# A change to a kernel

A Trainium2 kernel in Tile. Each change is traced through the code before it is run; then its result is given, and at the end why.

## The inputs

From the reference program:

~~~python
D_MODEL = 1024
BATCH = 1
SEQ = 256
DEPTH = 2
WINDOWS = (128, 512, 2048)
DILATIONS = (1, 4, 16)
N_GROUPS = 3
HEADS_PER_GROUP = 8
HEAD_DIM = 128
N_ATTN_HEADS = N_GROUPS * HEADS_PER_GROUP
ATTN_OUT_WIDTH = HEADS_PER_GROUP * HEAD_DIM
QKV_WIDTH = N_GROUPS * 3 * HEADS_PER_GROUP * HEAD_DIM
NUM_BUCKETS = 32
MAX_DISTANCE = 2048
LRU_WIDTH = D_MODEL
LRU_BLOCKS = 4
LRU_BLOCK_WIDTH = LRU_WIDTH // LRU_BLOCKS
LRU_CONV_WIDTH = 4
LRU_C = 8.0
D_FF = 3 * D_MODEL
FFN_CONV_WIDTH = 3
RMS_EPS = 1e-6
NEG_INF = -1e30
N_ATTN_LAYERS = (DEPTH + 1) // 2
N_LRU_LAYERS = DEPTH // 2
DEPTH_2 = 1
CTX_LEN = 256
GRID_W = 64
N_HEADS_GDN = 4
N_HEADS_RET = 4
W_GDN = N_HEADS_GDN * HEAD_DIM
W_RET = N_HEADS_RET * HEAD_DIM
MIX_WIDTH = W_GDN + W_RET
IN_COLS = 4 * W_GDN + 4 * N_HEADS_GDN + 4 * W_RET
CONV_K = 5
CHUNK = 64
D_FF_2 = ((8 * D_MODEL + 3 * 256 - 1) // (3 * 256)) * 256
ROPE_THETA = 10000.0
ROPE_SEQ_PAIRS = 16
ROPE_ROW_PAIRS = 24
ROPE_COL_PAIRS = 24
NORM_EPS = 1e-6
def setup_inputs(seed=0):
    out = dict(first_inputs(seed))
    for name, value in second_inputs(seed + 1).items():
        if name != "x":
            out[name + "_2"] = value
    return out
def setup_inputs(seed=0):
    import zlib
    import numpy as np
    out = dict(_drawn_inputs(seed))
    spreads = {}
    factors = {'lru_ga_b': 8.0,
     'lru_gx_b': 8.0,
     'ada_b_2': 3.05,
     'norm_mix_g_2': 3.425,
     'norm_ffn_g_2': 3.069,
     'gdn_a_log_2': 3.271,
     'gdn_norm_g_2': 8.0,
     'ret_norm_g_2': 6.952}
    for name, (base, spread) in spreads.items():
        noise = np.random.default_rng([zlib.crc32(name.encode()), seed]).standard_normal(out[name].shape)
        drawn = base * np.exp(spread * noise) if base else spread * noise
        out[name] = jnp.asarray(drawn.astype(out[name].dtype))
    for name, factor in factors.items():
        out[name] = (out[name] * factor).astype(out[name].dtype)
    return out
~~~

## The kernel

This version passes the check below. Parts that the changes do not touch are left out, as marked.

~~~python
from contextlib import ExitStack
import numpy as np
import concourse.bass as bass
# ... lines 4 to 9 stand in the diff
PSUM = bass.MemoryType.PSUM
DRAM = bass.MemoryType.DRAM
SEQ = 256
KT = 8
HEADS = 8
NH = 4
# ... lines 16 to 21 left out
SX = 32.0
# ... lines 23 to 27 left out
QSCALE = 128 ** -0.5
TS = (slice(0, 128), slice(128, 256))
# ... lines 30 to 45 left out
class K:
    def __init__(self, tc, ctx, d):
# ... lines 48 to 51 left out
        self.wf = pool("wf", 5)
        self.ws = pool("ws", 10)
        self.act = pool("act", 1)
        self.row = pool("row", 2)
        self.ps = pool("ps", 1, space=PSUM)
# ... lines 57 to 60 left out
        nc.sync.dma_start(self.vec, d["vec"])
        self.ident = self.const.tile([128, 128], F32, name="ident")
        nc.sync.dma_start(self.ident, d["ident"])
        self.one = self.const.tile([128, 1], F32, name="one")
# ... lines 65 to 73 stand in the diff
        while self.credit[name] > 0 and q:
            try:
                self.credit[name] -= next(q[0])
            except StopIteration:
                q.pop(0)
    def v(self, name, i=0, n=None):
        o, m = VEC[name]
        return self.vec[:, o + i:o + i + (m - i if n is None else n)]
    def split(self, hi, lo, src, scale):
        nc = self.nc
        nc.scalar.activation(hi, src, AF.Copy, scale=scale)
        nc.vector.scalar_tensor_tensor(lo, src, scale, hi, op0=ALU.mult, op1=ALU.subtract)
# ... lines 86 to 89 left out
            f = self.wf.tile([128, CH], F32, name="wf")
            nc.sync.dma_start(f, src[:, c:c + CH])
            hi = self.ws.tile([128, CH], F16, name="wh")
# ... lines 93 to 97 left out
        f = self.wf.tile([128, CH], F32, name="wf")
# ... lines 99 to 102 left out
        (sh, sl), (mh, ml) = st, mv
        nc.tensor.matmul(acc, sh, mh, start=start, stop=False, skip_group_check=True)
        nc.tensor.matmul(acc, sh, ml, start=False, stop=False, skip_group_check=True)
        nc.tensor.matmul(acc, sl, mh, start=False, stop=stop, skip_group_check=True)
    def mm(self, acc, st, mv, start=True, stop=True):
        self.nc.tensor.matmul(acc, st, mv, start=start, stop=stop, skip_group_check=True)
    def tile_fm(self, acc, chunk, h, start=True):
# ... lines 110 to 112 left out
    def spread(self, col, out=None):
        n = col.shape[-1]
        bc = self.ps.tile([128, n, 128], F32, name="stat") if out is None else out
# ... lines 116 to 118 left out
    def rstd(self, st, n):
        nc = self.nc
        m = st.shape[-1]
        s = self.row.tile([128, 8], F32, name="std")
        nc.scalar.activation(s[:, :m], st, AF.Sqrt, scale=1.0 / n, bias=self.eps)
        r = self.row.tile([128, 8], F32, name="rstd")
        nc.vector.reciprocal(r[:, :m], s[:, :m])
        return r[:, :m]
    def sumsq(self, src, scale=1.0):
# ... lines 128 to 134 stand in the diff
            yield st
    def pre_norm(self, gain, shift=None, src=None, dst=None):
        nc = self.nc
        src = self.x if src is None else src
        for st in self.sumsq(src if callable(src) else lambda k: src[:, k]):
            pass
        r = self.spread(self.rstd(st, 1024))
        if dst is None:
            dst = self.act.tile([128, 2, KT, SEQ], F16, name="h")
        hh, hl = dst[:, 0], dst[:, 1]
        for k in range(KT):
            t = self.row.tile([128, SEQ], F32, name="hn", bufs=3)
# ... lines 147 to 151 left out
    def lazy_norm(self, gain, shift=None):
        nc = self.nc
        h = self.act.tile([128, 2, KT, SEQ], F16, name="h")
        gs = self.row.tile([128, KT], F32, name="gs")
        nc.vector.tensor_scalar(gs, gain, SX, None, op0=ALU.mult)
# ... lines 157 to 165 left out
    def accs(self):
        return [self.ps.tile([128, 2, SEQ], F32, name=f"acc{i}") for i in range(4)]
    def post_norm(self, accs, gain, scale):
        nc = self.nc
        gs = self.row.tile([128, KT], F32, name="gs")
        nc.vector.tensor_scalar(gs, gain, scale, None, op0=ALU.mult)
# ... lines 172 to 182 left out
    def project_out(self, accs, src, mv, order=range(KT), fill=None):
# ... lines 184 to 192 left out
    def attention(self):
        nc, tc, d = self.nc, self.tc, self.d
        with ExitStack() as ctx:
            sb = ctx.enter_context(tc.tile_pool(name="at", bufs=2))
            one = ctx.enter_context(tc.tile_pool(name="at1", bufs=1))
            dr = ctx.enter_context(tc.tile_pool(name="atd", bufs=1, space=DRAM))
# ... lines 199 to 227 left out
    def bias_table(self, one, dr):
# ... lines 229 to 234 left out
        rows = dr.tile([24, 384], F32, name="rows")
# ... lines 236 to 242 left out
    def head_bias(self, sb, rows, h):
        tab = sb.tile([128, 3, 256], F32, name="tab")
        src = bass.AP(tensor=rows.tensor, offset=rows.offset + h * 384, ap=[[1, 128], [8 * 384, 3], [1, 256]])
# ... lines 246 to 248 left out
    def head(self, h, s, sb, hx, tab, vv, oh, ol):
# ... lines 250 to 264 left out
        sc = QSCALE / (SX * SX)
        a = slice(None)
        p0 = self.ps.tile([128, 3, 128], F32, name="acc0")
        for g in range(3):
            self.mm3(p0[:, g], pair(q, a, g, TS[0]), pair(k, a, g, TS[0]), g == 0, g == 2)
        nc.vector.scalar_tensor_tensor(lg0, p0, sc, rev(0, 3, 128), op0=ALU.mult, op1=ALU.add)
# ... lines 271 to 274 left out
        p2 = self.ps.tile([128, 256], F32, name="acc2")
# ... lines 276 to 278 left out
        for i, lg in enumerate((lg0, lg1)):
# ... lines 280 to 294 left out
        po = self.ps.tile([128, SEQ], F32, name="acc3")
# ... lines 296 to 300 left out
    def ffn(self, nff, src, h, evac, sp, accs, fill=0.0, tail=4):
# ... lines 302 to 320 left out
    def conv_ffn(self, layer):
        nc, tc, d = self.nc, self.tc, self.d
        with ExitStack() as ctx:
            sb = ctx.enter_context(tc.tile_pool(name="ff", bufs=2))
# ... lines 325 to 331 left out
            def evac(j, u):
                gv = sb.tile([128, 2, SEQ], F32, name="gv")
# ... lines 334 to 336 left out
                for s in range(2):
                    w = s * 24 + j
                    nc.scalar.activation(gv[:, s], u[:, s], AF.Identity, scale=cw[:, 2, w:w + 1],
                                         bias=cb[:, w:w + 1])
# ... lines 341 to 343 left out
                ge = sb.tile([128, SEQ], F32, name="ge")
# ... lines 345 to 368 left out
    def lru(self):
        nc, tc, d = self.nc, self.tc, self.d
        with ExitStack() as ctx:
            sb = ctx.enter_context(tc.tile_pool(name="lr", bufs=2))
            one = ctx.enter_context(tc.tile_pool(name="lr1", bufs=1))
# ... lines 374 to 387 left out
            ge = one.tile([128, KT, SEQ], F32, name="lge")
# ... lines 389 to 404 left out
            for half in range(2):
                us, qs = [], []
                for m in range(half * 4, half * 4 + 4):
# ... lines 408 to 413 left out
                    for w in range(2):
# ... lines 415 to 419 left out
                        nc.scalar.activation(t, acc, AF.Tanh, scale=0.5, bias=hb[:, w * 8 + m:w * 8 + m + 1])
                        th.append(t)
                    u = sb.tile([128, SEQ], F32, name="lu", bufs=4)
                    nc.scalar.activation(u, th[0], AF.Tanh, scale=m2[:, m:m + 1], bias=m2[:, m:m + 1])
                    nc.vector.scalar_tensor_tensor(hs[:, m], th[1], 1.0, xb[:, m], op0=ALU.add, op1=ALU.mult)
                    rc = sb.tile([128, SEQ], F32, name="rc")
                    nc.vector.tensor_scalar(rc, u, 1.0, None, op0=ALU.add)
                    nc.vector.reciprocal(rc, rc)
# ... lines 428 to 435 stand in the diff
                    u, q = us[i], qs[i]
                    nc.scalar.activation(q, q, AF.Sqrt)
                    nc.vector.tensor_tensor(q, q, hs[:, m], op=ALU.mult)
                    nc.vector.tensor_tensor_scan(hs[:, m], u, q, 0.0, op0=ALU.mult, op1=ALU.add)
                    nc.vector.tensor_tensor(hs[:, m], hs[:, m], ge[:, m], op=ALU.mult)
# ... lines 441 to 452 left out
        raw = self.wf.tile([128, CH], F32, name="wf")
        nc.sync.dma_start(raw, self.d[name].to_broadcast([128, CH]))
        cs = pool.tile([128, CH], F32, name="s" + name)
        nc.scalar.activation(cs, raw, AF.Tanh, scale=0.5)
        nc.vector.scalar_tensor_tensor(cs, cs, 1.0, raw, op0=ALU.add, op1=ALU.mult)
        return cs
    def ada_blocks(self, blocks, pairs, pool):
        nc = self.nc
        junk = pool.tile([128, CH], F16, name="junk", bufs=1)
        for b in blocks:
            w = self.wf.tile([128, CH], F32, name="wf")
# ... lines 464 to 467 left out
            yield float(len(pairs))
        s = slice(blocks[0], blocks[-1] + 1)
        for _, dst in pairs:
            nc.vector.tensor_tensor(dst[:, s], dst[:, s], self.v("adab", blocks[0], len(blocks)), op=ALU.add)
    def setup2(self):
        nc, d, c = self.nc, self.d, self.const
        self.mod = c.tile([128, 48], F32, name="mod")
# ... lines 475 to 487 stand in the diff
        nc.vector.tensor_scalar(self.cw2, self.v("cw2").rearrange("p (a b) -> p a b", a=5), INV, None, op0=ALU.mult)
        self.coef = c.tile([128, 8], F32, name="coef")
        nc.scalar.activation(self.coef, self.v("alog"), AF.Exp)
        nc.vector.tensor_scalar(self.coef[:, 0:4], self.coef[:, 0:4], -1.0, None, op0=ALU.mult)
        self.lg = c.tile([128, 8], F32, name="lg")
        lp = self.log1p_exp(self.v("rdl"), 8)
        nc.vector.tensor_scalar(self.lg, self.v("rdl"), 0.0, None, op0=ALU.min)
        nc.vector.tensor_tensor(self.lg, self.lg, lp, op=ALU.subtract)
        self.S = c.tile([128, 8, 128], F32, name="S")
        self.R = c.tile([128, 2, NH, 128], F32, name="R")
    def group(self, name):
        src = self.d["w_in"][["q", "k", "v", "z", "rq", "rk", "rv", "rg"].index(name)]
        return self.weights(src[:, 0:2 * CH]) + self.weights(src[:, 2 * CH:])
# ... lines 501 to 508 stand in the diff
            o = (k % 2) * 512 + i * 128
            self.mm3(acc, pair(chunks[k // 2], slice(None), slice(o, o + 128)), pair(h, slice(None), k),
                     k == 0, k == KT - 1)
        return acc
    def group_tm(self, chunks, h, t):
        acc = self.bank([128, 512])
# ... lines 515 to 519 left out
    def conv_group(self, name, gi, h, norm, extra=1.0):
        nc = self.nc
        dst = self.s1.tile([128, NH, SEQ], F32, name="gk" if name == "k" else "gv")
        chunks = self.group(name)
        for i in range(NH):
            acc = self.group_fm(chunks, h, i)
            w = gi * 4 + i
            o = dst[:, i]
            nc.scalar.activation(o, acc, AF.Copy, scale=self.cw2[:, 2, w:w + 1])
            for s, j in ((slice(2, 256), slice(0, 254)), (slice(1, 256), slice(0, 255)),
                         (slice(0, 255), slice(1, 256)), (slice(0, 254), slice(2, 256))):
                tap = 2 + j.start - s.start
                nc.vector.scalar_tensor_tensor(o[:, s], acc[:, j], self.cw2[:, tap, w:w + 1], o[:, s],
                                               op0=ALU.mult, op1=ALU.add)
            th = self.row.tile([128, SEQ], F32, name="th")
            nc.scalar.activation(th, o, AF.Tanh, scale=0.5)
            nc.vector.scalar_tensor_tensor(o, th, 1.0, o, op0=ALU.add, op1=ALU.mult)
            yield 2.7
# ... lines 538 to 544 stand in the diff
            r = self.rstd(st, 4)
            yield 1.8
            for i in range(0, NH, 2):
                bc = self.spread(r[:, i * 2:i * 2 + 4], self.up.tile([128, 4, 128], F32, name="u"))
                nc.vector.scalar_tensor_tensor(dst[:, i:i + 2], dst[:, i:i + 2], 0.5 * extra,
                                               bc.rearrange("p (a b) -> p a b", a=2), op0=ALU.mult, op1=ALU.mult)
                yield 1.0
        return dst
    def token_major(self, src, name, scale=1.0):
        nc = self.nc
        dst = self.s2.tile([128, 2, NH, 128], F32, name="t" + name)
# ... lines 556 to 562 left out
    def gates(self, h):
# ... lines 564 to 572 left out
        beta = self.s1.tile([128, 2, 8], F32, name="beta")
        nc.scalar.activation(beta, p[:, :, 8:16], AF.Tanh, scale=0.5 * INV)
        nc.vector.tensor_scalar(beta, beta, 0.5, 0.5, op0=ALU.mult, op1=ALU.add)
        yield 1.6
        lp = self.log1p_exp(xa.rearrange("p a b -> p (a b)"), 16)
        gs = self.s1.tile([128, 2, 8], F32, name="gs")
        nc.vector.scalar_tensor_tensor(gs.rearrange("p a b -> p (a b)"), xa.rearrange("p a b -> p (a b)"), 0.0, lp,
                                       op0=ALU.max, op1=ALU.add)
        for t in range(2):
# ... lines 582 to 709 stand in the diff
            for dd in range(2):
                t = step if dd == 0 else 1 - step
                c = t * 2 + dd
                el, ek, sc = sm[:, c, 1, 4:8], sm[:, c, 2, 0:4], sm[:, c, 2, 4:8]
                S = self.S[:, dd * 4:dd * 4 + 4]
                zero = not lat and step == 0
                be = beta[:, t, dd * 4:dd * 4 + 4]
# ... lines 717 to 723 stand in the diff
                        self.mm(p[:, i], k[:, i, TS[t]], S[:, i], i == 0, True)
                    z = self.tmp()
                    for i in range(NH):
# ... lines 727 to 752 stand in the diff
                    if zero:
                        nc.scalar.activation(S, p, AF.Copy)
                    else:
# ... lines 756 to 762 stand in the diff
        pos = self.s0.tile([128, 2, 2], F32, name="rpos")
        nc.sync.dma_start(pos, self.d["rpos"])
        ch = self.group("rk")
# ... lines 766 to 773 left out
            a = self.s0.tile([128, NH, 128], F32, name="e1")
# ... lines 775 to 786 left out
        for dd in range(2):
            p = self.up.tile([128, NH, 128], F32, name="u")
            for t in range(2):
                e = self.s0.tile([128, 4], F32, name="rz")
                nc.vector.tensor_scalar(e, self.lg[:, dd * 4:dd * 4 + 4], pos[:, dd, t:t + 1], None, op0=ALU.mult)
                nc.scalar.activation(e, e, AF.Exp)
                kz = self.s0.tile([128, NH, 128], F32, name="z")
                nc.vector.tensor_tensor(kz, rk[:, t], b3(e), op=ALU.mult)
                for i in range(NH):
                    self.mm(p[:, i], kz[:, i], rv[:, t, i], t == 0 and i == 0, t == 1)
                yield 1.0
            nc.scalar.activation(self.R[:, dd], p, AF.Copy)
    def ret_tables(self):
        nc, s3 = self.nc, self.s3
        dist = s3.tile([128, 4, 384], F32, name="qe")
        nc.sync.dma_start(dist, self.d["dist"])
        self.rrow = s3.tile([128, 2, SEQ], F32, name="rrow")
        nc.sync.dma_start(self.rrow, self.d["rrow"])
        self.decay = s3.tile([128, NH, 384], F32, name="decay")
        for i in range(NH):
            e = [self.tmq().rearrange("p a b -> p (a b)")[:, 0:384] for _ in range(2)]
            for dd in range(2):
                nc.scalar.activation(e[dd], dist[:, dd], AF.Exp, scale=self.lg[:, dd * 4 + i:dd * 4 + i + 1])
                nc.gpsimd.tensor_tensor(e[dd], e[dd], dist[:, 2 + dd], op=ALU.mult)
            nc.gpsimd.tensor_tensor(self.decay[:, i], e[0], e[1], op=ALU.add)
            yield 0.1
    def rope_fm(self, name, h, scale):
        nc, side = self.nc, self.s3
        ch = self.group(name)
        dst = side.tile([128, NH, SEQ], F32, name="l" + name)
        if not hasattr(self, "ropel"):
            self.ropel = side.tile([128, 2, SEQ], F32, name="ropel")
            nc.sync.dma_start(self.ropel, self.d["rope_lat"])
        for i in range(NH):
            acc = self.group_fm(ch, h, i)
            sw = self.row.tile([128, SEQ], F32, name="hn", bufs=3)
            nc.scalar.activation(sw[0:64], acc[64:128], AF.Copy, scale=INV * scale)
            nc.scalar.activation(sw[64:128], acc[0:64], AF.Copy, scale=INV * scale)
            nc.vector.scalar_tensor_tensor(dst[:, i], acc, INV * scale, self.ropel[:, 0], op0=ALU.mult, op1=ALU.mult)
            nc.vector.tensor_tensor(sw, sw, self.ropel[:, 1], op=ALU.mult)
            nc.vector.tensor_tensor(dst[:, i], dst[:, i], sw, op=ALU.add)
            yield 2.7
        return dst
# ... lines 830 to 836 stand in the diff
            nc.vector.scalar_tensor_tensor(dst[:, i], dst[:, i], 1.0, acc, op0=ALU.add, op1=ALU.mult)
            yield 2.7
        return dst
    def retention(self, h, ys):
        nc, side = self.nc, self.s3
        rq = yield from self.rope_fm("rq", h, 1.0)
        rk = yield from self.rope_fm("rk", h, QSCALE)
        ch = self.group("rv")
        rv = side.tile([128, 2, NH, 128], F32, name="rv")
        for t in range(2):
            acc = self.group_tm(ch, h, t)
# ... lines 848 to 854 stand in the diff
                self.mm(s[:, t], rk[:, i, TS[t]], rq[:, i], t == 0, True)
            pt = self.tmq().rearrange("p (t a) b -> p t (a b)", t=2)
            nc.vector.tensor_tensor(pt[:, 0], s[:, 0], self.decay[:, i, 128:384], op=ALU.mult)
            nc.vector.tensor_tensor(pt[:, 1], s[:, 1], self.decay[:, i, 0:256], op=ALU.mult)
            o = self.bank([128, SEQ])
# ... lines 860 to 879 stand in the diff
            nc.vector.scalar_tensor_tensor(oc[:, i], oc[:, i], self.hg[:, 1:2], sg[:, i], op0=ALU.mult, op1=ALU.mult)
            yield 0.9
        self.finish(st, oc, ys, 4)
        yield 2.0
    def finish(self, st, oc, ys, base):
# ... lines 885 to 891 left out
    def gdn_out(self, sz, ys):
        nc, side = self.nc, self.s3
        st = self.ps.tile([128, 8], F32, name="stat")
        oc = self.s2.tile([128, NH, SEQ], F32, name="y")
        for t in range(2):
            sq = self.tmp().rearrange("p a b -> p (a b)")
            nc.scalar.activation(sq, self.o[t].rearrange("p a b -> p (a b)"), AF.Square)
            for i in range(NH):
                c = i * 2 + t
                self.mm(st[:, c:c + 1], sq[:, i * 128:i * 128 + 128], self.one, t == 0 and i == 0, True)
            nc.vector.scalar_tensor_tensor(oc[:, :, TS[t]], self.o[t], self.hg[:, 0:1], sz[:, :, TS[t]],
                                           op0=ALU.mult, op1=ALU.mult)
        self.finish(st, oc, ys, 0)
    def lat_mod(self, shift, scale, gain, dst):
        nc = self.nc
        nc.vector.scalar_tensor_tensor(dst, scale, 1.0, gain, op0=ALU.add, op1=ALU.mult)
        return dst, shift
    def ctx_norm(self):
        nc = self.nc
        gs, sh = self.lat_mod(self.cmod[:, 0:8], self.cmod[:, 8:16], self.v("nmg"), self.cgs)
        hc = self.s1.tile([128, 2, KT, SEQ], F16, name="hc")
        def src(k):
# ... lines 914 to 916 left out
        self.pre_norm(gs, sh, src=src, dst=hc)
        self.hc = (hc[:, 0], hc[:, 1])
        yield 4.0
    def ctx_early(self):
        h = self.hc
        self.cb = yield from self.gates(h)
# ... lines 923 to 928 stand in the diff
                next(gen)
            except StopIteration as e:
                return e.value
    def first_block(self, todo):
        tc = self.tc
        if self.second:
            self.s1 = self.ctx.enter_context(tc.tile_pool(name="s1", bufs=1))
# ... lines 936 to 947 left out
        if self.second:
            self.s2 = self.ctx2.enter_context(tc.tile_pool(name="s2", bufs=1))
# ... lines 950 to 952 left out
        self.fill(1e9)
    def block2(self):
        nc, tc, d = self.nc, self.tc, self.d
        self.s3 = self.ctx2.enter_context(tc.tile_pool(name="s3", bufs=1))
        tables = self.ret_tables()
        gs, sh = self.lat_mod(self.mod[:, 0:8], self.mod[:, 8:16], self.v("nmg"), self.cgs)
# ... lines 959 to 975 stand in the diff
        self.gate_add(accs, self.mod[:, 16:24], INV)
        self.ctx2.close()
        with ExitStack() as ctx:
            sb = ctx.enter_context(tc.tile_pool(name="f2", bufs=2))
            self.ffp = ctx.enter_context(tc.tile_pool(name="f2p", bufs=6))
            gs, sh = self.lat_mod(self.mod[:, 24:32], self.mod[:, 32:40], self.v("nfg"), self.cgs)
            h = self.pre_norm(gs, sh)
# ... lines 983 to 999 left out
    def gate_add(self, accs, gate, scale):
        nc = self.nc
        gs = self.row.tile([128, KT], F32, name="gs")
        nc.vector.tensor_scalar(gs, gate, scale, None, op0=ALU.mult)
        for m in range(KT):
            nc.vector.scalar_tensor_tensor(self.x[:, m], accs[m // 2][:, m % 2], gs[:, m:m + 1], self.x[:, m],
                                           op0=ALU.mult, op1=ALU.add)
# ... lines 1007 to 1016 stand in the diff
    if k.second:
        k.setup2()
    k.first_block(todo)
    if k.second:
        k.block2()
    k.store(out)
def t5_bucket(dist):
    max_exact = 16
    dd = np.maximum(dist, 1).astype(np.float64)
# ... lines 1026 to 1035 left out
def constants():
# ... lines 1037 to 1039 left out
    for g in range(3):
        for u in range(384):
            dist = u - 127
            if dist >= 0 and dist % DILATIONS[g] == 0 and dist <= WINDOWS[g]:
                hot[t5_bucket(np.array(dist)), g, u] = 1.0
            else:
                hot[32, g, u] = -1e30
# ... lines 1047 to 1059 stand in the diff
    c["rope_lat"] = np.stack([np.concatenate([cos, cos], 1).T, np.concatenate([-sin, sin], 1).T], axis=1)
    cos, sin = rope_angles(i, np.zeros(256), np.zeros(256))
    t = np.stack([np.concatenate([cos, cos], 1), np.concatenate([sin, sin], 1)], axis=1)
    c["rope_ctx"] = t.reshape(2, 128, 2, 128).transpose(1, 0, 2, 3)
    c["rpos"] = np.stack([255 - i, i]).reshape(2, 2, 128).transpose(2, 0, 1)
    dist = np.arange(384)[None, :] - np.arange(128)[:, None] - 128
    c["dist"] = np.stack([np.maximum(dist, 0), np.maximum(-dist, 0), dist >= 0, dist <= 0], axis=1)
    c["rrow"] = np.broadcast_to(np.stack([i + 1, 256 - i])[None], (128, 2, 256))
    return c
def cols(a, n):
    return np.ascontiguousarray(np.asarray(a).reshape(-1, n, 128).transpose(2, 0, 1).reshape(128, -1))
def ktiles(w):
    k, n = w.shape
    return w.reshape(k // 128, 128, n).transpose(1, 0, 2)
def layout(i):
    i = {k: np.asarray(v) for k, v in i.items()}
    d = constants()
    d["x"] = ktiles(i["x"][0].T)
    d["ctx"] = ktiles(i["ctx_2"][0].T)
# ... lines 1079 to 1094 left out
    blocks = np.empty((4, 6, 128, 3072), np.float32)
# ... lines 1096 to 1132 left out
~~~

## The check

Each version is built for the chip and then run in the instruction-level simulator with its race detector on. The run must end, and the outputs must be finite and agree with the reference within bounds. A version can fail by a data race, a semaphore race, a deadlock, NaN or inf, wrong values, a read of memory that it has not written, or a refusal by the build. The simulator fills memory that was never written with NaN and refuses most reads of bytes that still belong to an earlier tile. Tile gives a tile its slot at its first write; tiles of one tag take their slots in the order in which the code first writes them, while other ready work may be reordered; a deadlock over slots is found when the kernel is built. The race detector takes semaphore waits and drains, with what follows from them, as order. Queue order serves between TensorE's matmuls and transposes, except in the row-tile case below; on another engine it does not order a compute instruction's write after an earlier compute instruction's read, whatever the distance. It also counts as data races, when nothing orders them, two engines on one PSUM bank and 32-partition quadrant, reads included; two matmuls from different row tiles of one tiling mode into one bank and quadrant; and two Pool instructions in which different Q7 cores both read or both write the same 16 partitions, the cores being counted from each operand's start partition. A wait on an engine's compute instruction covers its earlier compute instructions. Most reads of SBUF or PSUM bytes last written under another tensor's name are refused, padding included.

## Change 1, to the kernel above

~~~diff
--- before.py
+++ after.py
@@ -4,6 +4,7 @@
 from concourse import mybir
 F32 = mybir.dt.float32
 F16 = mybir.dt.float16
+BF16 = mybir.dt.bfloat16
 AF = mybir.ActivationFunctionType
 ALU = mybir.AluOpType
 AX = mybir.AxisListType
@@ -65,9 +66,9 @@
         nc.gpsimd.memset(self.one, 1.0)
         self.eps = self.const.tile([128, 1], F32, name="eps")
         nc.gpsimd.memset(self.eps, EPS)
-        self.fillers = {"main": [], "ada": []}
-        self.credit = {"main": 0.0, "ada": 0.0}
-        self.lat, self.turn = False, 0
+        self.fillers = {"main": [], "ada": [], "lat": []}
+        self.credit = {"main": 0.0, "ada": 0.0, "lat": 0.0}
+        self.lat, self.q_done, self.turn, self.gturn = False, False, 0, 0
     def fill(self, budget, name="main"):
         q = self.fillers[name]
         self.credit[name] = min(self.credit[name], 0.0) + budget
@@ -128,7 +129,7 @@
         nc = self.nc
         st = self.ps.tile([128, 2], F32, name="stat")
         for k in range(KT):
-            sq = self.row.tile([128, SEQ], F32, name="sq", bufs=4)
+            sq = self.row.tile([128, SEQ], F32, name="sq", bufs=3)
             nc.scalar.activation(sq, src(k), AF.Square, scale=scale)
             for t in range(2):
                 self.mm(st[:, t:t + 1], sq[:, TS[t]], self.one, k == 0 and t == 0, k == KT - 1)
@@ -428,8 +429,7 @@
                     q = sb.tile([128, SEQ], F32, name="lq", bufs=4)
                     nc.vector.scalar_tensor_tensor(q, u, 0.0, rc, op0=ALU.max, op1=ALU.mult)
                     nc.vector.tensor_tensor(q, q, rc, op=ALU.mult)
-                    nc.vector.tensor_scalar(u, u, -1.0, 1.0, op0=ALU.mult, op1=ALU.add)
-                    nc.vector.tensor_tensor(u, u, rc, op=ALU.mult)
+                    nc.vector.tensor_scalar(u, rc, 2.0, -1.0, op0=ALU.mult, op1=ALU.add)
                     us.append(u)
                     qs.append(q)
                 for i, m in enumerate(range(half * 4, half * 4 + 4)):
@@ -475,13 +475,19 @@
         self.cmod = c.tile([128, 16], F32, name="cmod")
         self.tri = c.tile([128, 2, 128], F32, name="tri")
         nc.sync.dma_start(self.tri, d["tri"])
-        self.masks = c.tile([128, 5, 128], F32, name="masks")
+        self.masks = c.tile([128, 4, 128], F32, name="masks")
+        self.maskb = c.tile([128, 2, 128], BF16, name="maskb")
+        self.identb = c.tile([128, 128], BF16, name="identb")
         self.cgs = c.tile([128, KT], F32, name="cgs")
         self.hg = c.tile([128, 2], F32, name="hg")
         nc.vector.tensor_scalar(self.hg, self.vec[:, VEC["gng"][0]:VEC["gng"][0] + 2], 0.5 * INV, None, op0=ALU.mult)
         nc.sync.dma_start(self.masks, d["masks"])
+        big = self.row.tile([128, SEQ], F32, name="sq", bufs=3)
+        nc.sync.dma_start(big, d["big"])
+        nc.scalar.activation(self.maskb, big.rearrange("p (a b) -> p a b", a=2), AF.Copy)
+        nc.scalar.activation(self.identb, self.ident, AF.Copy)
         self.wab = (c.tile([128, 128], F16, name="wabh"), c.tile([128, 128], F16, name="wabl"))
-        wab = self.row.tile([128, SEQ], F32, name="sq", bufs=4)[:, 0:128]
+        wab = self.row.tile([128, SEQ], F32, name="sq", bufs=3)[:, 0:128]
         nc.sync.dma_start(wab, d["w_ab"])
         self.split(self.wab[0], self.wab[1], wab, SW)
         self.cw2 = c.tile([128, 5, 12], F32, name="cw2")
@@ -501,8 +507,9 @@
     def bank(self, shape):
         if not self.lat:
             return self.up.tile(shape, F32, name="u")
-        self.turn ^= 1
-        return self.ps.tile(shape, F32, name=f"acc{2 + self.turn}")
+        self.turn += 1
+        n = self.turn % 2 + 2 if self.q_done else self.turn % 4
+        return self.ps.tile(shape, F32, name=f"acc{n}")
     def group_fm(self, chunks, h, i):
         acc = self.bank([128, SEQ])
         for k in range(KT):
@@ -538,7 +545,7 @@
         if norm:
             st = self.ps.tile([128, 8], F32, name="stat")
             for i in range(NH):
-                sq = self.row.tile([128, SEQ], F32, name="sq", bufs=4)
+                sq = self.row.tile([128, SEQ], F32, name="sq", bufs=3)
                 nc.scalar.activation(sq, dst[:, i], AF.Square)
                 for t in range(2):
                     self.mm(st[:, i * 2 + t:i * 2 + t + 1], sq[:, TS[t]], self.one, i == 0 and t == 0, True)
@@ -582,128 +589,164 @@
             nc.vector.tensor_tensor(gs[:, t], gs[:, t], self.coef, op=ALU.mult)
         return beta, gs
     def gb(self, shape=(128, NH, 128)):
-        if self.lat:
+        self.gturn += 1
+        if self.lat and self.gturn % 3:
             return self.up.tile(list(shape), F32, name="u")
         return self.ps.tile(list(shape), F32, name="g")
     def tmq(self):
         return self.s3.tile([128, NH, 128], F32, name="tmq", bufs=2)
     def tmp(self):
-        return self.s2.tile([128, NH, 128], F32, name="tmp", bufs=6)
-    def gdn(self, k, v, beta, gs, q=None):
+        return self.s2.tile([128, NH, 128], F32, name="tmp", bufs=5)
+    def scale_heads(self, dst, src, cols):
+        for i in range(NH):
+            self.nc.scalar.activation(dst[:, i], src[:, i], AF.Copy, scale=cols[:, i:i + 1])
+    def cumul(self, gs, t, dd, mask):
+        g = self.gb()
+        for i in range(NH):
+            self.mm(g[:, i], gs[:, t, dd * 4 + i:dd * 4 + i + 1].to_broadcast([128, 128]), self.tri[:, dd], i == 0, True)
+        return g, lambda: self.mm(g, self.identb, self.maskb[:, mask:mask + 1].to_broadcast([128, NH, 128]), False, True)
+    def decays(self, beta, gs):
+        nc = self.nc
+        sm = self.s2.tile([128, 4, 4, 8], F32, name="sm")
+        p = self.ps.tile([128, 4, 8], F32, name="stat")
+        for c in range(4):
+            t, dd = c // 2, c % 2
+            src = gs[:, t, dd * 4:dd * 4 + 4]
+            self.mm(p[:, c, 0:4], self.tri[:, dd], src, c == 0, True)
+            self.mm(p[:, c, 4:8], self.one.to_broadcast([128, 128]), src, False, True)
+        nc.vector.tensor_copy(sm[:, :, 0], p)
+        nc.vector.tensor_scalar(sm[:, :, 3, 0:4], sm[:, :, 0, 0:4], -1.0, None, op0=ALU.mult)
+        nc.vector.tensor_tensor(sm[:, :, 2, 0:4], sm[:, :, 0, 4:8], sm[:, :, 0, 0:4], op=ALU.subtract)
+        for dd in range(2):
+            sgn = 1.0 if dd == 0 else -1.0
+            e = lambda i, s: sm[:, dd::2, i, s]
+            nc.scalar.activation(e(2, slice(0, 4)), e(2, slice(0, 4)), AF.Exp, scale=sgn)
+            nc.scalar.activation(e(1, slice(0, 8)), e(0, slice(0, 8)), AF.Exp, scale=sgn)
+        nc.vector.tensor_scalar(sm[:, 0::2, 2, 4:8], sm[:, 0::2, 1, 0:4], -1.0, None, op0=ALU.mult)
+        nc.vector.scalar_tensor_tensor(sm[:, 1::2, 2, 4:8], sm[:, 1::2, 1, 0:4], -1.0, beta[:, :, 4:8],
+                                       op0=ALU.mult, op1=ALU.mult)
+        return sm
+    def blocks(self, ap, size, odd):
+        v = ap.rearrange("p n (g w b) -> p n g w b", w=2, b=size)
+        return v[:, :, :, odd]
+    def merge(self, u, sl, di, dt, zt, dd):
+        nc = self.nc
+        for lv, size in enumerate((16, 32, 64)):
+            last = size == 64
+            z = self.tmp() if last else zt[lv]
+            ze = self.blocks(z, size, 0)
+            p = self.gb((128, NH, 64))
+            for i in range(NH):
+                self.mm(p[:, i], u[:, sl.start + i], self.blocks(dt, size, 0)[:, i], i == 0, True)
+            mk = self.blocks(self.masks[:, 1 + lv:2 + lv], size, 0).to_broadcast([128, NH, 64 // size, size])
+            nc.vector.tensor_tensor(ze, p.rearrange("p n (g b) -> p n g b", b=size), mk, op=ALU.mult)
+            yield 1.0
+            if not last:
+                p = self.gb((128, 2, NH, 64))
+                for i in range(NH):
+                    self.mm(p[:, 0, i], di[:, i], ze[:, i], i == 0, True)
+                for i in range(NH):
+                    self.mm(p[:, 1, i], z[:, i], self.blocks(di, size, 1)[:, i], False, True)
+                for w, o in ((0, self.blocks(dt, size, 0)), (1, self.blocks(di, size, 1))):
+                    nc.vector.tensor_tensor(o, o, p[:, w].rearrange("p n (g b) -> p n g b", b=size), op=ALU.subtract)
+                yield 1.0
+                continue
+            nc.scalar.activation(u[:, sl], di if dd == 0 else dt, AF.Copy)
+            p = self.gb((128, NH, 64))
+            rows = slice(0, 64) if dd == 0 else slice(64, 128)
+            for i in range(NH):
+                if dd == 0:
+                    self.mm(p[0:64, i], z[:, i, 0:64], di[:, i, 64:128], i == 0, True)
+                else:
+                    self.mm(p[:, i], di[:, i], z[:, i, 0:64], i == 0, True)
+            o = u[rows, sl, 64:128] if dd == 0 else u[rows, sl, 0:64]
+            nc.vector.tensor_tensor(o, o, p[rows], op=ALU.subtract)
+            yield 1.0
+    def gdn(self, k, v, beta, gs, lat=False):
         nc, s2, d = self.nc, self.s2, self.d
-        lat = q is not None
         tk = yield from self.token_major(k, "k")
         tv = yield from self.token_major(v, "v", 0.5)
-        if lat:
-            q = yield from q()
-        b3 = lambda a: a.unsqueeze(2).to_broadcast([128, NH, 128])
-        m3 = lambda i: self.masks[:, i].unsqueeze(1).to_broadcast([128, NH, 128])
         u = s2.tile([128, 16, 128], F32, name="U")
         ud = s2.tile([128, 32, 32], F32, name="ud")
         nc.gpsimd.memset(ud, 0.0)
-        sm = s2.tile([128, 4, 4, 8], F32, name="sm")
+        zt = [s2.tile([128, NH, 128], F32, name=f"z{lv}") for lv in range(2)]
+        for z in zt:
+            nc.gpsimd.memset(z, 0.0)
+        sm = self.decays(beta, gs)
         if lat:
             qe = self.s3.tile([128, 4, NH, 128], F32, name="qe")
             pq = self.s3.tile([128, 4, NH, 128], F32, name="pq")
+        yield 1.0
         for t in range(2):
             kp = self.gb()
             for i in range(NH):
                 self.mm(kp[:, i], k[:, i, TS[t]], k[:, i, TS[t]], i == 0, True)
-            kk = self.tmp()
-            nc.scalar.activation(kk, kp, AF.Copy)
-            if lat:
-                kq = self.ps.tile([128, NH, 128], F32, name="g")
-                for i in range(NH):
-                    self.mm(kq[:, i], k[:, i, TS[t]], q[:, i, TS[t]], i == 0, True)
+            kb = [self.tmp(), self.tmp()]
+            for dd in range(2):
+                self.scale_heads(kb[dd], kp, beta[:, t, dd * 4:dd * 4 + 4])
             for dd in range(2):
                 c = t * 2 + dd
-                sgn = 1.0 if dd == 0 else -1.0
-                g = self.gb()
+                g, mask = self.cumul(gs, t, dd, 0)
+                if lat:
+                    nc.scalar.activation(qe[:, c], g, AF.Exp, scale=1.0 if dd == 0 else -1.0)
+                mask()
+                e1 = pq[:, c] if lat and dd == 0 else self.tmp()
                 for i in range(NH):
-                    self.mm(g[:, i], gs[:, t, dd * 4 + i:dd * 4 + i + 1].to_broadcast([128, 128]),
-                            self.tri[:, dd], i == 0, True)
-                dg = self.tmp()
-                gc = sm[:, c, 0, 0:4]
-                nc.vector.tensor_tensor(dg, g, self.ident.unsqueeze(1).to_broadcast([128, NH, 128]), op=ALU.mult)
-                nc.vector.reduce_sum(gc, dg, axis=AX.X)
-                e1 = self.tmp()
-                for i in range(NH):
-                    nc.vector.scalar_tensor_tensor(e1[:, i], g[:, i], gc[:, i:i + 1], self.masks[:, 0],
-                                                   op0=ALU.subtract, op1=ALU.add)
-                nc.scalar.activation(e1, e1, AF.Exp)
-                last = g[:, :, 127 if dd == 0 else 0]
-                eg, el, ek, sc = (sm[:, c, 1, 0:4], sm[:, c, 1, 4:8], sm[:, c, 2, 0:4], sm[:, c, 2, 4:8])
-                nc.vector.tensor_tensor(ek, last, gc, op=ALU.subtract)
-                nc.scalar.activation(ek, ek, AF.Exp, scale=sgn)
-                nc.scalar.activation(el, last, AF.Exp, scale=sgn)
-                nc.scalar.activation(eg, gc, AF.Exp, scale=sgn)
-                if dd == 0:
-                    nc.vector.tensor_scalar(sc, eg, -1.0, None, op0=ALU.mult)
-                else:
-                    nc.vector.scalar_tensor_tensor(sc, eg, -1.0, beta[:, t, 4:8], op0=ALU.mult, op1=ALU.mult)
-                for i in range(NH):
-                    nc.vector.scalar_tensor_tensor(u[:, c * 4 + i], kk[:, i], beta[:, t, dd * 4 + i:dd * 4 + i + 1],
-                                                   e1[:, i], op0=ALU.mult, op1=ALU.mult)
-                if lat:
-                    ge = self.tmp()
-                    nc.scalar.activation(ge, g, AF.Exp, scale=sgn)
-                    nc.gpsimd.tensor_tensor(qe[:, c], q[:, :, TS[t]], ge, op=ALU.mult)
-                    if dd == 1:
-                        e1 = self.tmp()
-                        for i in range(NH):
-                            nc.vector.scalar_tensor_tensor(e1[:, i], g[:, i], gc[:, i:i + 1], self.masks[:, 1],
-                                                           op0=ALU.subtract, op1=ALU.add)
-                        nc.scalar.activation(e1, e1, AF.Exp, scale=-1.0)
-                    nc.vector.tensor_tensor(pq[:, c], kq, e1, op=ALU.mult)
-                yield 2.0
-            yield 1.0
+                    nc.scalar.activation(e1[:, i], g[:, i], AF.Exp, bias=sm[:, c, 3, i:i + 1])
+                nc.vector.tensor_tensor(u[:, c * 4:c * 4 + 4], kb[dd], e1, op=ALU.mult)
+                if lat and dd == 1:
+                    g, mask = self.cumul(gs, t, dd, 1)
+                    mask()
+                    for i in range(NH):
+                        nc.scalar.activation(pq[:, c, i], g[:, i], AF.Exp, scale=-1.0, bias=sm[:, c, 0, i:i + 1])
+                yield 3.0
         for b in range(4):
             s = slice(b * 32, b * 32 + 32)
-            nc.scalar.activation(ud[s, :, 0:16], u[s, :, s].rearrange("p n f -> p f n"), AF.Copy)
+            src = u[s, :, s].rearrange("p n f -> p f n")
+            if b % 2:
+                nc.vector.tensor_copy(ud[s, :, 0:16], src)
+            else:
+                nc.scalar.activation(ud[s, :, 0:16], src, AF.Copy)
         flat = lambda a: a.rearrange("p a b -> p (a b)")
         xt = s2.tile([128, 32, 32], F32, name="xt")
         nc.vector.transpose(flat(xt), flat(ud))
         y = s2.tile([128, 32, 32], F32, name="y")
         nc.sync.dma_start(flat(y), d["eye"].to_broadcast([128, 1024]))
         yt = s2.tile([128, 32, 32], F32, name="ud")
-        for j in range(31):
-            r, n = 31 - j, j + 1
-            o = yt[:, 0:r, 0:n]
-            nc.vector.tensor_tensor(o, xt[:, j + 1:32, j:j + 1].to_broadcast([128, r, n]),
-                                    y[:, j:j + 1, 0:n].to_broadcast([128, r, n]), op=ALU.mult)
-            nc.vector.tensor_tensor(y[:, j + 1:32, 0:n], y[:, j + 1:32, 0:n], o, op=ALU.subtract)
-            if j % 8 == 7:
-                yield 0.5
+        def at(a, row, col, dims):
+            return bass.AP(tensor=a.tensor, offset=a.offset + row * 32 + col, ap=[a.ap[0], [528, 2]] + dims)
+        for j in range(15):
+            r, n = 15 - j, j + 1
+            o = at(yt, 0, 0, [[32, r], [1, n]])
+            low = at(y, j + 1, 0, [[32, r], [1, n]])
+            nc.vector.tensor_tensor(o, at(xt, j + 1, j, [[32, r], [0, n]]), at(y, j, 0, [[0, r], [1, n]]), op=ALU.mult)
+            nc.vector.tensor_tensor(low, low, o, op=ALU.subtract)
+        yield 6.0
         w = s2.tile([128, 32, 32], F32, name="xt")
         nc.vector.transpose(flat(w), flat(y))
         w2 = s2.tile([128, 32, 32], F32, name="ud")
         nc.vector.transpose(w2, y.rearrange("p a b -> p b a"))
-        yield 0.5
-        bd = self.masks[:, 4].rearrange("p (b f) -> p b f", b=4).unsqueeze(1).to_broadcast([128, NH, 4, 32])
+        bd = self.masks[:, 0].rearrange("p (b f) -> p b f", b=4).unsqueeze(1).to_broadcast([128, NH, 4, 32])
         for c in range(4):
-            dd = c % 2
             sl = slice(c * 4, c * 4 + 4)
             di, dt = self.tmp(), self.tmp()
             for o, src in ((di, w), (dt, w2)):
                 nc.vector.tensor_tensor(o.rearrange("p n (b f) -> p n b f", b=4), bd,
                                         src[:, :, sl].rearrange("p f n -> p n f").unsqueeze(2).to_broadcast([128, NH, 4, 32]),
                                         op=ALU.mult)
-            for lv in range(2):
-                z = self.tmp()
-                p = self.gb()
+            yield from self.merge(u, sl, di, dt, zt, c % 2)
+        if lat:
+            q = self.need_q()
+            for t in range(2):
+                kq = self.gb()
                 for i in range(NH):
-                    self.mm(p[:, i], u[:, c * 4 + i], dt[:, i], i == 0, True)
-                nc.vector.tensor_tensor(z, p, m3(2 + lv), op=ALU.mult)
-                yield 1.0
-                for o, left, right in ((dt, di, z), (di, z, di)):
-                    if lv == 1 and (o is di) != (dd == 0):
-                        continue
-                    p = self.gb()
-                    for i in range(NH):
-                        self.mm(p[:, i], left[:, i], right[:, i], i == 0, True)
-                    nc.vector.tensor_tensor(o if lv == 0 else u[:, sl], o, p, op=ALU.subtract)
-                    yield 1.0
-        if lat:
+                    self.mm(kq[:, i], k[:, i, TS[t]], q[:, i, TS[t]], i == 0, True)
+                for dd in range(2):
+                    c = t * 2 + dd
+                    nc.vector.tensor_tensor(pq[:, c], kq, pq[:, c], op=ALU.mult)
+                    nc.vector.tensor_tensor(qe[:, c], q[:, :, TS[t]], qe[:, c], op=ALU.mult)
+                yield 2.0
+            self.q_done = True
             self.o = [self.ps.tile([128, NH, 128], F32, name=f"acc{t}") for t in range(2)]
         first = {0: True, 1: True}
         for step in range(2):
@@ -717,7 +760,7 @@
                 base = tv[:, t]
                 if dd == 1:
                     base = self.tmp()
-                    nc.gpsimd.tensor_tensor(base, tv[:, t], b3(be), op=ALU.mult)
+                    self.scale_heads(base, tv[:, t], be)
                 if not zero:
                     p = self.gb()
                     for i in range(NH):
@@ -727,26 +770,25 @@
                         nc.vector.scalar_tensor_tensor(z[:, i], p[:, i], sc[:, i:i + 1], base[:, i],
                                                        op0=ALU.mult, op1=ALU.add)
                     base = z
-                    yield 1.0
+                    yield 2.0
                 p = self.gb()
                 for i in range(NH):
                     self.mm(p[:, i], u[:, c * 4 + i], base[:, i], i == 0, True)
                 vn = self.tmp()
                 if dd == 0:
-                    nc.vector.tensor_tensor(vn, p, b3(be), op=ALU.mult)
+                    nc.vector.tensor_tensor(vn, p, be.unsqueeze(2).to_broadcast([128, NH, 128]), op=ALU.mult)
                 else:
                     nc.scalar.activation(vn, p, AF.Copy)
-                yield 1.0
+                yield 1.5
                 if lat:
                     o = self.o[t]
                     for i in range(NH):
                         self.mm(o[:, i], S[:, i], qe[:, c, i], first[t] and i == 0, False)
                         self.mm(o[:, i], vn[:, i], pq[:, c, i], False, not first[t])
                     first[t] = False
-                    yield 2.0
                 if not (lat and step == 1):
                     kd = self.tmp()
-                    nc.gpsimd.tensor_tensor(kd, tk[:, t], b3(ek), op=ALU.mult)
+                    self.scale_heads(kd, tk[:, t], ek)
                     p = self.gb()
                     for i in range(NH):
                         self.mm(p[:, i], kd[:, i], vn[:, i], i == 0, True)
@@ -756,7 +798,7 @@
                         for i in range(NH):
                             nc.vector.scalar_tensor_tensor(S[:, i], S[:, i], el[:, i:i + 1], p[:, i],
                                                            op0=ALU.mult, op1=ALU.add)
-                    yield 1.0
+                    yield 1.5
     def ret_ctx(self, h):
         nc = self.nc
         b3 = lambda a: a.unsqueeze(2).to_broadcast([128, NH, 128])
@@ -830,7 +872,7 @@
     def silu_group(self, name, h):
         nc = self.nc
         ch = self.group(name)
-        dst = self.s3.tile([128, NH, SEQ], F32, name="srg" if name == "rg" else "lrk")
+        dst = self.s3.tile([128, NH, SEQ], F32, name="srg") if name == "rg" else self.s1.tile([128, NH, SEQ], F32, name="gv")
         for i in range(NH):
             acc = self.group_fm(ch, h, i)
             nc.scalar.activation(dst[:, i], acc, AF.Tanh, scale=0.5 * INV)
@@ -848,7 +890,7 @@
             nc.scalar.activation(rv[:, t], acc, AF.Copy, scale=INV)
             yield 5.2
         sg = yield from self.silu_group("rg", h)
-        oc = self.s2.tile([128, NH, SEQ], F32, name="xt")
+        oc = rq
         for i in range(NH):
             s = self.bank([128, 2, SEQ])
             for t in range(2):
@@ -860,20 +902,18 @@
             for dd in range(2):
                 qx = self.row.tile([128, SEQ], F32, name="hn", bufs=3)
                 nc.scalar.activation(qx, self.rrow[:, dd], AF.Exp, scale=self.lg[:, dd * 4 + i:dd * 4 + i + 1])
-                nc.gpsimd.tensor_tensor(qx, qx, rq[:, i], op=ALU.mult)
+                nc.vector.tensor_tensor(qx, qx, rq[:, i], op=ALU.mult)
                 self.mm(o, self.R[:, dd, i], qx, dd == 0, False)
             for t in range(2):
                 self.mm(o, rv[:, t, i], pt[:, t], False, t == 1)
             nc.scalar.activation(oc[:, i], o, AF.Copy)
             yield 2.6
-        mean = side.tile([128, 128], F32, name="mean")
-        nc.gpsimd.memset(mean, 1.0 / 128)
         st = self.ps.tile([128, 8], F32, name="stat")
         for i in range(NH):
             p = self.bank([128, SEQ])
-            self.mm(p, mean, oc[:, i])
-            nc.vector.tensor_tensor(oc[:, i], oc[:, i], p, op=ALU.subtract)
-            sq = self.row.tile([128, SEQ], F32, name="sq", bufs=4)
+            self.mm(p, self.one.to_broadcast([128, 128]), oc[:, i])
+            nc.vector.scalar_tensor_tensor(oc[:, i], p, -1.0 / 128, oc[:, i], op0=ALU.mult, op1=ALU.add)
+            sq = self.row.tile([128, SEQ], F32, name="sq", bufs=3)
             nc.scalar.activation(sq, oc[:, i], AF.Square)
             for t in range(2):
                 self.mm(st[:, i * 2 + t:i * 2 + t + 1], sq[:, TS[t]], self.one, i == 0 and t == 0, True)
@@ -923,6 +963,10 @@
         self.ck = yield from self.conv_group("k", 1, h, True)
         yield from self.ret_ctx(h)
         self.cv = yield from self.conv_group("v", 2, h, False)
+    def need_q(self):
+        while self.q is None:
+            self.fill(1.0, "lat")
+        return self.q
     def run(self, gen):
         while True:
             try:
@@ -959,17 +1003,27 @@
         h = self.pre_norm(gs, sh)
         yt = self.s1.tile([128, 2, KT, SEQ], F16, name="hc")
         ys = (yt[:, 0], yt[:, 1])
+        self.lat = True
         beta, gv = self.run(self.gates(h))
         k = self.run(self.conv_group("k", 1, h, True))
         v = self.run(self.conv_group("v", 2, h, False))
-        self.run(tables)
-        self.lat = True
-        g = self.gdn(k, v, beta, gv, q=lambda: self.conv_group("q", 0, h, True, QSCALE))
-        self.run(g)
-        r = self.retention(h, ys)
-        self.run(r)
-        sz = self.run(self.silu_group("z", h))
-        self.gdn_out(sz, ys)
+        self.q = None
+        def others():
+            self.q = yield from self.conv_group("q", 0, h, True, QSCALE)
+            yield from tables
+            yield from self.retention(h, ys)
+        def z():
+            self.sz = yield from self.silu_group("z", h)
+        self.fillers["lat"] += [others()]
+        for cost in self.gdn(k, v, beta, gv, lat=True):
+            if self.q_done and self.fillers["lat"] and len(self.fillers["lat"]) == 1 and not self.zq:
+                self.fillers["lat"].append(z())
+                self.zq = True
+            self.fill(self.wrate * cost, "lat")
+        if not self.zq:
+            self.fillers["lat"].append(z())
+        self.fill(1e9, "lat")
+        self.gdn_out(self.sz, ys)
         self.lat = False
         accs = self.accs()
         self.project_out(accs, d["w_o2"], lambda k: (ys[0][:, k], ys[1][:, k]), order=(4, 5, 6, 7, 0, 1, 2, 3))
@@ -1007,10 +1061,10 @@
     def store(self, out):
         self.nc.sync.dma_start(out, self.x)
 ORDER = ("attn", "ffn0", "lru", "ffn1", "all")
-def body(tc, ctx, d, out, stop="all", start=None, rate=2.0, gap=11.0):
+def body(tc, ctx, d, out, stop="all", start=None, rate=3.0, gap=11.0, wrate=1.2):
     k = K(tc, ctx, d)
     k.ctx = ctx
-    k.rate, k.gap = rate, gap
+    k.rate, k.gap, k.wrate, k.zq = rate, gap, wrate, False
     todo = ORDER[ORDER.index(start) + 1 if start else 0:ORDER.index(stop) + 1]
     k.second = "all" in todo
     k.ctx2 = ctx.enter_context(ExitStack())
@@ -1047,13 +1101,11 @@
     c["hot"] = hot
     p, f = np.arange(128)[:, None], np.arange(128)[None, :]
     c["tri"] = np.stack([p <= f, p >= f], axis=1).astype(np.float32)
-    masks = np.zeros((128, 5, 128), np.float32)
-    masks[:, 0] = np.where(f >= p, 0.0, -1e30)
-    masks[:, 1] = np.where(p >= f, 0.0, 1e30)
-    masks[:, 2] = (p // 32 % 2 == 1) & (f // 32 == p // 32 - 1)
-    masks[:, 3] = (p >= 64) & (f < 64)
-    masks[:, 4] = p // 32 == f // 32
-    c["masks"] = masks
+    c["big"] = np.concatenate([np.where(f >= p, 0.0, -1e30), np.where(p >= f, 0.0, 1e30)], axis=1)
+    masks = [p // 32 == f // 32]
+    for n in (16, 32, 64):
+        masks.append((p // n % 2 == 1) & (f // n == p // n - 1))
+    c["masks"] = np.stack(masks, axis=1)
     c["eye"] = np.eye(32, dtype=np.float32).reshape(1, 1024)
     i = np.arange(256)
     cos, sin = rope_angles(np.full(256, 256.0), i // 64, i % 64)
~~~

### Trace

1. The diff, in order.
 - A BF16 name; a third filler queue "lat"; flags `q_done`, `gturn`.
 - Row tag "sq" goes from 4 to 3 slots in all printed uses.
 - LRU: `u` becomes `2*rc-1`.
 - Setup: `masks` has 4 planes; new `maskb` (bf16), loaded through a "sq" tile `big`, and `identb` (bf16), copied from `self.ident`.
 - `bank` rotates acc0..3 until `q_done`, then acc2/3. `gb` mixes tag "u" and "g".
 - `tmp` has 5 slots. New `scale_heads`, `cumul`, `decays`, `blocks`, `merge`; `gdn` rewritten with 16-row solves and a third merge level.
 - `z` goes to tag "gv" of s1; retention's `oc = rq`; the mean uses `self.one`.
 - `block2` interleaves q, tables and retention with gdn. Constants are reshaped.

2. LRU: `rc = 1/(1+u)`, so `(1-u)*rc = 2*rc-1`. `q` has read `u` in the lines before the overwrite. Equal up to rounding.

3. Constants: `masks` is now a stack of booleans. Is a float tile fed from bool? `dist` and `rpos` are already integer stacks feeding F32 tiles, so a conversion lies among the left-out lines. Closed. `big` is [128,256], matching the "sq" tile and `maskb` as [128,2,128].

4. Mask by matmul. `cumul` writes g heads 0..3 with start only at i=0. The Trainium skill (PSUM page) states that a `first_mm` clears the bank's bits and that later writes overwrite clear columns and set their bits. So the mask matmul, start=False over 512 columns, adds everywhere. For lat, `g` is read by ACT (into `qe`) before `mask()`; Tile orders that WAR. Identity times ±1e30 stays finite in bf16, off-diagonal products are 0, and exp of about -1e30 is 0. No NaN.

5. `decays`. Column 0:4 is `tri.T @ gs`, the old `gc`; 4:8 is the total, the old `last` for both directions (index 127 for dd=0, 0 for dd=1). `sm[...,3]` is `-gc`, the bias of e1. `e(1, 0:8)` yields eg and el; slot 2 holds ek and sc. `sm[:,1::2,2,4:8]` is [128,2,4], as is `beta[:,:,4:8]`. The backward `pq` is exp(-g-mask+gc), the old form. All are written before their reads.

6. The 16-row solve. `at` steps 528 = 16*32+16, from one diagonal block to the next. For j=0: r=15, n=1, rows 1..15 and 17..31. For j=7: r=8, n=8. For j=14: r=1, n=15, rows 15 and 31. Largest index: 528+15*32+14 = 1022 < 1024. `yt` is read only where it was just written. `y` starts as the identity, so its in-32 off-diagonal parts stay 0, as a 16-block start needs. `w` and `w2` are full writes.

7. `merge`. u is upper, so u.T is lower. Size 16: `p = u.T @ dt(even columns)`, 4x16=64 columns per head, masked to odd rows and even columns into `ze`. Does `z` hold unwritten columns? `memset(z, 0.0)` filled zt[0], zt[1]; only even columns are overwritten. `p[:,0]` is dt·z (even columns), `p[:,1]` is z.T·di (odd columns); together 2*4*64=512 fp32, one bank. Size 32 is alike. At 64, `z` is a fresh tmp, but only columns 0:64 are written and only 0:64 read. dd=0 updates u[0:64, 64:128] by z.T·di; dd=1 updates u[64:128, 0:64] by dt·z. Both match the old algebra. `p[0:64]` is read on rows 0:64 only; all matmuls have K=128, so no row tiles mix.

8. tmp slots. t loop: kb twice and e1 up to two, 4 at most. Merge: di, dt, z are 3. Recurrence: base, z, vn, kd are 4. Five suffice.

9. Tag "gv" (s1, presumably one slot) now takes v, q, then z. q's first head can be emitted after token_major's first yield, before `tv` reads v. Can it block? q's first write waits for v's release; v's reads need PE, "g"/"u" and s2 slots, while q, until that write, holds only acc banks and weights. Those do not meet, and ready work may be reordered, so v's readers go ahead. z is appended only after `q_done`, when q's readers have been emitted. Closed.

10. Tag "qe" in s3: `dist` of `ret_tables` shares it with gdn's `qe`. gdn writes `qe` first (after T+1.0 of cost; tables come only after 14.6 of filler work), so `dist` waits until the recurrence's last read of `qe`. Does the recurrence wait for something behind `dist`? Its `self.o` takes acc0/acc1, and `bank` rotates through these before `q_done`. A retention score tile in acc0 needing `decay` would close a cycle. The budget decides.
 - Filler before scores: q 10.8+1.8+2.0=14.6, tables 0.4, rq 10.8, rk 10.8, rv 10.4, rg 10.8: 57.8.
 - gdn cost before `q_done`: 1+12+6+20+4=43, plus token_major's T; times 1.2 gives 51.6+1.2T.
 - Scores would start before `q_done` only if T exceeds about 5.2 for four token halves. The yields of token_major are left out. A comparable four-matmul block (`kz`) yields 1.0, which would give 56.4.
 On such values the bank readers before `q_done` are the k, v and q convolutions, ropes, rv and silu, none needing `decay`. Afterwards only acc2/3 serve retention, and gdn uses neither.

11. The other shared tags. "stat": decays and the q norm each fill and consume it without a yield; retention's `st` begins later, and gdn_out's comes after `fill(1e9)`. "g"/"u": every gdn tile is read before its yield. "hn" and "tmq" are not used by gdn.

12. Retention: `oc = rq`; head i's rq is read by the score matmuls and both `qx` products before `oc[:, i]` is written, and Tile orders the WAR. `self.one` broadcast with scale -1/128 equals the former mean subtraction. The step-0 stationary is legal as `gs` broadcast was.

13. Engines: removed Pool multiplies become ACT or DVE; none of the new Pool work touches PSUM. `memset` tiles are per-tile ordered. bf16 operands are paired, with fp32 PSUM output. Space: s2 gains 4 KiB and loses 2, the row pool loses 1, mean loses 0.5; small.

14. No certain fault appears. The riskiest new access is the first write of `dist` behind `qe` while acc0/acc1 pass to `self.o`; it closes by `n = self.turn % 2 + 2 if self.q_done` and the filler budget, with a narrow margin resting on unseen yields. The forecast is a pass, with a slot deadlock as the main alternative.

Verdict before the run: it passes the check (chance of passing: 73 in 100).

### Result

The version deadlocked.

~~~text
DeadlockException: Deadlock detected!
Tile qe_12367 (needed by I-12368, InstDMACopy from kernel.py::844) is waiting for a slot of tag 'qe' (without tag= or offset=, a tile's tag is its name) of pool 's3' (bufs=1); all of that tag's slots are held by qe_12133.
Tile wh_13655 (needed by I-13657, InstActivation from kernel.py::85) is waiting for a slot of tag 'wh' (without tag= or offset=, a tile's tag is its name) of pool 'ws' (bufs=10); all of that tag's slots are held by wh_13408, wh_13414, wh_13420, wh_13426, wh_13619, wh_13625, wh_13631, wh_13637, wh_13643, wh_13649.
Tile acc3_13209 (needed by I-13210, InstMatmult from kernel.py::109) is waiting for a slot of tag 'acc3' (without tag= or offset=, a tile's tag is its name) of pool 'ps' (bufs=1); all of that tag's slots are held by acc3_13179.
Tile acc0_13197 (needed by I-13234, InstMatmult from kernel.py::109) is waiting for a slot of tag 'acc0' (without tag= or offset=, a tile's tag is its name) of pool 'ps' (bufs=1); all of that tag's slots are held by acc0_13185.
Tile hn_13300 (needed by I-13301, InstActivation from kernel.py::904) is waiting for a slot of tag 'hn' (without tag= or offset=, a tile's tag is its name) of pool 'row' (bufs=3); all of that tag's slots are held by hn_13263, hn_13267, hn_13296.
Tile acc2_13262 (needed by I-13266, InstMatmult from kernel.py::109) is waiting for a slot of tag 'acc2' (without tag= or offset=, a tile's tag is its name) of pool 'ps' (bufs=1); all of that tag's slots are held by acc2_13215.
Tile wf_13978 (needed by I-13979, InstDMACopy from kernel.py::92) is waiting for a slot of tag 'wf' (without tag= or offset=, a tile's tag is its name) of pool 'wf' (bufs=5); all of that tag's slots are held by wf_13653, wf_13659, wf_13961, wf_13966, wf_13972.
If the tiles on a line above must be live at the same time, raise bufs= for their tag or give some of them another tag.
  line 1180, in kernel: with _tile.TileContext(nc) as tc, ExitStack() as ctx:
~~~

## Trying a fix

Step 10 names this cycle but trusts the budget. Tile numbering places retention's `o` (acc0_13185) before `self.o` (acc0_13197): a score block preceded `q_done`. qe_12367 is `dist`, behind gdn's qe_12133. Running `tables` before gdn removes the dependence on `qe`'s release at any budget, without another SBUF tag.

~~~diff
--- before.py
+++ after.py
@@ -1008,8 +1008,8 @@
         k = self.run(self.conv_group("k", 1, h, True))
         v = self.run(self.conv_group("v", 2, h, False))
+        self.run(tables)
         self.q = None
         def others():
             self.q = yield from self.conv_group("q", 0, h, True, QSCALE)
-            yield from tables
             yield from self.retention(h, ys)
         def z():
~~~

`dist` now takes the `qe` slot first and frees it after the tables, so `decay` needs nothing of gdn. Scores in acc0 or acc1 before `q_done` can finish and release the bank to `self.o`. Tags and sizes stay unchanged, so no space is added. The remaining risk is a fault that the deadlock hid, such as values in the new solve, or a race; retention also starts 0.4 of filler work earlier. A pass is likelier than not. Chance of passing: 77 in 100.

The patched version passed the check.

The run confirms that the slot deadlock is gone and that the check finds no other fault behind it; the patched version was not run on a chip. The patch is a cure. It gives up the tables' work as filler beside gdn, 0.4 of cost, and keeps the rest of the change. That `o` preceded `self.o` is read from the ids. Another place to mend is `name="qe"` in `ret_tables`: a tag of its own needs 6 KiB more per partition, untested.

## Why change 1 failed

Tile gives a slot at the first write and keeps the order of a tag's first writes. With one slot (bufs=1), an earlier holder must therefore be able to finish without anything that its successor has to produce. Before the change, `self.run(tables)` stood before gdn, and `self.run(g)` ended before `self.run(r)` began. So `dist` had left tag "qe" before gdn's `qe`, and no retention tile could stand before `self.o`. After it, retention's `o` in acc0 needs `pt`, which needs `decay` and so `dist`; `dist` waits for gdn's `qe`, whose last readers write `self.o`, and `self.o` waits for acc0.

On a chip. The build stops while the instructions are being ordered, so no program exists and nothing reaches a chip.

The trace in hindsight. Step 10 found the exact cycle, then closed it with a miscount. It took `merge` as 5 per call in "1+12+6+20+4=43". Sizes 16 and 32 each yield 1.0 twice, and size 64 yields 1.0 after `ze` and once at the end. That is 6 per call and 24 for the four, so the sum is 47.

Times 1.2 that is 56.4+1.2T, against 57.8 for the filler before the scores. The scores then start before `q_done` once T exceeds about 1.17, not 5.2. The step's own estimate, T=4 by analogy with `kz`, gives 61.2, past the limit.

The step also rested a narrow margin on T, whose yields are not printed, by analogy alone. Apart from the budget, nothing in `others` or `bank` holds score tiles off acc0 and acc1 until the tables exist. Step 14 repeated the error in "closes by `n = self.turn % 2 + 2 if self.q_done` and the filler budget". The patched version leaves the scores free to start before `q_done` and passes, because `decay` no longer waits for gdn.

To carry over. When a change interleaves two generators by a cost budget and they share tags, recount every `yield`, inner-loop levels included, and check for a cycle at the point where one may run ahead; here a miscount of 4 hid it.
